# A change to a kernel

A Trainium2 kernel in raw Bass. Each change is traced through the code before it is run; then its result is given, and at the end why.

## The inputs

From the reference program:

~~~python
D_MODEL = 2048
BATCH = 1
SEQ = 256
DEPTH = 2
CHUNK = 64
Q_BLOCK = 128
N_MIXERS = 2
N_MLA_LAYERS = (DEPTH + 1) // 2
N_FOX_LAYERS = DEPTH // 2
MLA_HEADS = 16
MLA_Q_LORA = 512
MLA_KV_LORA = 512
MLA_NOPE_DIM = 128
MLA_ROPE_DIM = 64
MLA_V_DIM = 128
ROPE_THETA = 10000.0
FOX_HEADS = 16
FOX_HEAD_DIM = D_MODEL // FOX_HEADS
D_FF = -(-8 * D_MODEL // (3 * 256)) * 256
DEEPNORM_ALPHA = (2 * DEPTH) ** 0.25
DEEPNORM_BETA = (8 * DEPTH) ** -0.25
LN_EPS = 1e-5
RMS_EPS = 1e-6
kernel_name = "hybrid_mla_fox_deepnorm_adaln_trunk"
~~~

The reference program's inputs, by name, type and shape:

~~~text
x: float32 [1, 256, 2048]
c: float32 [1, 2048]
positions: int32 [1, 256]
ada_w: float32 [2, 2048, 12288]
ada_b: float32 [2, 12288]
ln1_g: float32 [2, 2048]
ln1_b: float32 [2, 2048]
ln2_g: float32 [2, 2048]
ln2_b: float32 [2, 2048]
ffn_w1: float32 [2, 2048, 5632]
ffn_w3: float32 [2, 2048, 5632]
ffn_w2: float32 [2, 5632, 2048]
mla_w_down: float32 [1, 2048, 1088]
mla_q_norm: float32 [1, 512]
mla_w_uq: float32 [1, 512, 3072]
mla_kv_norm: float32 [1, 512]
mla_w_uk: float32 [1, 512, 2048]
mla_w_uv: float32 [1, 512, 2048]
mla_w_o: float32 [1, 2048, 2048]
fox_w_in: float32 [1, 2048, 6160]
fox_b_f: float32 [1, 16]
fox_w_o: float32 [1, 2048, 2048]
~~~

## The kernel

This version passes the check below. Parts that the changes do not touch are left out, as marked.

~~~python
from contextlib import ExitStack
import numpy as np
import concourse.bass as bass
from concourse import mybir
F32 = mybir.dt.float32
F32R = mybir.dt.float32r
I32 = mybir.dt.int32
ALU = mybir.AluOpType
ACT = mybir.ActivationFunctionType
P = 128
D = 2048
S = 256
# ... lines 13 to 16 left out
H = 16
DH = 128
LORA = 512
LC = LORA // P
ROPE = 64
RH = ROPE // 2
# ... lines 23 to 36 left out
MODS = 6
SH_A, SC_A, G_A, SH_F, SC_F, G_F = range(MODS)
# ... lines 39 to 41 left out
GROUPS = 4
HG = H // GROUPS
QB = HG * QH // 2
# ... lines 45 to 47 left out
FOX_GROUP = 3 * KC // UC
PROJ = (GROUPS * MLA_GROUP, GROUPS * FOX_GROUP)
GROUP_UNITS = (MLA_GROUP, FOX_GROUP)
TICKS = H + 3
PAIRS = KC // UC
FIRST_OUT = 2 * PAIRS - 2
SPLIT = 4
END = 8
STASH = END - RING
OUT_PIECES = 4
ON_PE = 2
FOX_F = PAIRS + 1
FOX_CUM = 2 * PAIRS + 3
TWIN = 32
TOTAL = sum(PROJ) + 1 + 2 * (4 * PAIRS + 3 * D_FF // P * 4 // UC)
LAST_DOWN = TOTAL - 4 * FF_PASSES[-1] * 4 // UC
ADA_HEAD = 2 * KC
ADA_ORDER = ([(0, q, c) for c in range(KC) for q in (SC_A, SH_A)]
             + [(0, G_A, c) for c in range(KC)]
             + [(0, q, c) for c in range(KC) for q in (SC_F, SH_F)]
             + [(l, q, c) for l, q in ((0, G_F), (1, SC_A), (1, SH_A),
                                       (1, G_A), (1, SC_F), (1, SH_F), (1, G_F)) for c in range(KC)])
LATE_C = KC - UC
ADA_EARLY = ADA_HEAD + KC + 2 * LATE_C
ADA_WIDE_UNTIL = 55
ADA_GATE_UNTIL = 60
ADA_LOW_UNTIL = 80
def ada_slots():
    slots = []
    for n in range(len(ADA_ORDER)):
        if n < ADA_HEAD:
            slots.append(n % 7)
        elif n < ADA_WIDE_UNTIL:
            slots.append((2, 0, 1, 7, 8)[(n - ADA_HEAD) % 5])
        elif n < ADA_GATE_UNTIL:
            slots.append((2, 0, 1)[(n - ADA_WIDE_UNTIL) % 3])
        elif n < ADA_LOW_UNTIL:
            slots.append((9, 10, 1, 0)[(n - ADA_GATE_UNTIL) % 4])
        else:
            slots.append(n % 2)
    return slots
ADA_SLOT = ada_slots()
def ada_loads(n):
    return sum(s == ADA_SLOT[n] for m, s in enumerate(ADA_SLOT[:n + 1]) if m != ADA_HEAD - 1)
def ada_slot_free(n):
    return max((m + 1 for m in range(n) if ADA_SLOT[m] == ADA_SLOT[n]), default=0)
def ada_last(slot):
    return 1 + max(n for n, s in enumerate(ADA_SLOT) if s == slot)
def ada_end(layer, part):
    return 1 + max(n for n, (l, q, c) in enumerate(ADA_ORDER) if (l, q) == (layer, part))
class Place:
    def __init__(self):
        self.unit = self.pe = self.block = self.turn = self.turn_act = self.step = self.ada = 0
# ... lines 101 to 112 stand in the diff
def one_ada(i):
    return i % 4 == 2 and i < H
GATE_TICK = H // 2 + 1
def two_pi_parts():
    left, parts = 2 * np.pi, []
    for _ in range(4):
        e = int(np.floor(np.log2(left)))
        piece = np.floor(left / 2.0 ** (e - 7)) * 2.0 ** (e - 7)
        parts.append(float(piece))
        left -= piece
    return parts + [float(np.float32(left))]
def trunk(nc, A, rows, out):
    x_d = A["x"][0].rearrange("(t p) d -> p t d", p=P)
    out_d = out[0].rearrange("(t p) d -> p t d", p=P)
    base = -(-nc.sbuf_base // 32) * 32
    at = [base]
    def place_at(name, shape, dt, offset):
        return nc.alloc_sbuf_tensor_at(name, shape, dt, offset=offset)
    def new(name, shape, dt=F32):
        here = at[0]
        at[0] += -(-int(np.prod(shape[1:])) * 4 // 32) * 32
        return place_at(name, shape, dt, here)
    KB = 1024
    a0 = at[0]
    hT_hi = new("hT_hi", [P, KC, S], F32R)
    hT_lo = new("hT_lo", [P, KC, S], F32R)
    h32 = place_at("h32", [P, KC, S], F32, a0)
    down_w = place_at("down_w", [P, DOWN_SLOTS, DOWN], F32, a0 + 16 * KB)
    end_hi = place_at("end_hi", [P, STASH, UNIT], F32R, a0)
    end_lo = place_at("end_lo", [P, STASH, UNIT], F32R, a0 + 16 * KB)
    ada_wide = place_at("ada_wide", [P, 2, 2 * D], F32, a0)[:, :, D:2 * D]
    b0 = at[0]
    at[0] += 48 * KB
    ada_head = place_at("ada_head", [P, 4, D], F32, b0)
    ada_low = place_at("ada_low", [P, 2, D], F32, b0)
    qlT_hi = place_at("qlT_hi", [P, LC, S], F32R, b0)
    qlT_lo = place_at("qlT_lo", [P, LC, S], F32R, b0 + 4 * KB)
    kvT_hi = place_at("kvT_hi", [P, LC, S], F32R, b0 + 8 * KB)
    kvT_lo = place_at("kvT_lo", [P, LC, S], F32R, b0 + 12 * KB)
    mla_q = place_at("mla_q", [P, 2, T, HG * QH], F32, b0 + 16 * KB)
    kpe = place_at("kpe", [P, T, 2, P], F32, b0 + 44 * KB)
    cos = place_at("cos", [P, T, 2, RH], F32, b0 + 46 * KB)
    sin = place_at("sin", [P, T, 2, RH], F32, b0 + 46 * KB + KB // 2)
    mla_k = place_at("mla_k", [P, 2, T, NB], F32, b0 + 28 * KB)
    mla_v = place_at("mla_v", [P, 2, T, NB], F32, b0 + 36 * KB)
    lat = place_at("lat", [P, 2, T, LORA], F32, b0 + 36 * KB)
    early_o_hi = place_at("early_o_hi", [P, H - HG, S], F32R, b0)
    early_o_lo = place_at("early_o_lo", [P, H - HG, S], F32R, b0 + 12 * KB)
    fox_q = place_at("fox_q", [P, 2, T, NB], F32, b0 + 24 * KB)
    fox_k = place_at("fox_k", [P, 2, T, NB], F32, b0 + 32 * KB)
    fox_v = place_at("fox_v", [P, 2, T, NB], F32, b0 + 40 * KB)
    uT_hi = place_at("uT_hi", [P, U_CHUNKS, S], F32R, b0)
    uT_lo = place_at("uT_lo", [P, U_CHUNKS, S], F32R, b0 + 24 * KB)
# ... lines 166 to 172 left out
    p_sb = place_at("p_sb", [P, 2, 3 * P], F32, c0 + 8 * KB)
    pT = place_at("pT", [P, 2, 3 * P], F32, c0 + 11 * KB)
# ... lines 175 to 187 left out
    rope_t = place_at("rope_t", [P, 4, T * HG * RH], F32, d0)
# ... lines 189 to 219 left out
    nmax = new("nmax", [P, 2, 2])
    psums = new("psums", [P, 2, 2])
# ... lines 222 to 240 left out
    def o_chunk(layer, h):
        if layer == 0 or h >= H - HG:
            return hT_hi[:, h, :], hT_lo[:, h, :]
        return early_o_hi[:, h, :], early_o_lo[:, h, :]
    with ExitStack() as ctx:
        ps = ctx.enter_context(nc.psum_tensor("ps", [P, 8, NB], F32))
# ... lines 247 to 298 left out
        gate_turn_ready = sem("gate_turn_ready")
# ... lines 300 to 309 left out
        qp_copied = sem("qp_copied")
        scored = sem("scored")
        masked = sem("masked")
        exp_done = sem("exp_done")
# ... lines 314 to 316 left out
        pT_copied = sem("pT_copied")
        pv_done = sem("pv_done")
        o_hi = sem("o_hi")
        o_lo = sem("o_lo")
# ... lines 321 to 342 left out
        def _(sp):
# ... lines 344 to 366 left out
            def load_out(layer, w):
# ... lines 368 to 370 left out
                for n in range(2 * PAIRS, 4 * PAIRS):
                    if n == 2 * PAIRS + RING:
                        load_ln(2 * layer, ("ln1_g", "ln1_b"), layer, o_lo, H * (layer + 1))
# ... lines 374 to 459 left out
        def _(act):
# ... lines 461 to 496 left out
            def evict(dst, scale=1.0):
                act.wait_ge(units_used, pl.pe)
                p = 2 * (pl.block % 2)
                for t in range(T):
                    ins = nc.scalar.activation(dst(t), ps[:, p + t, :][:, 0:dst(t).shape[-1]], ACT.Copy,
                                               scale=scale if isinstance(scale, float) else scale(t))
                free_pair(ins)
            def turn_affine(first):
                act.wait_ge(turned, pl.turn + 1)
                act.wait_ge(turned_out, pl.turn - 1)
                for c in range(UC):
# ... lines 508 to 510 left out
                    ins = nc.scalar.activation(o, i, ACT.Identity, scale=gcol[:, 0, n:n + 1],
                                               bias=gcol[:, 1, n:n + 1])
# ... lines 513 to 515 left out
            def half_affine(first, half):
# ... lines 517 to 519 left out
                for c in range(UC * half, UC * (half + 1)):
# ... lines 521 to 523 left out
                    ins = nc.scalar.activation(o, i, ACT.Identity, scale=gcol[:, 0, n:n + 1],
                                               bias=gcol[:, 1, n:n + 1])
# ... lines 526 to 537 left out
            def turn_gain(dst, b, gain):
                act.wait_ge(turned, pl.turn + 1)
                for c in range(UC):
                    n = UC * b + c
                    ins = nc.scalar.activation(dst[:, n, :], ps[:, 4 + pl.turn % 2, c * S:(c + 1) * S],
                                               ACT.Copy, scale=nrm_col[:, gain + n:gain + n + 1])
# ... lines 544 to 546 left out
            def normalise(k, t, a, b):
                act.wait_ge(nmean_ready, T * k + t + 1)
                nc.scalar.activation(xa[:, t, a:b], xa[:, t, a:b], ACT.Identity, scale=rstd[:, t:t + 1],
                                     bias=nmean[:, t:t + 1]).then_inc(norm_act, 1)
# ... lines 551 to 585 left out
            def norm_out():
# ... lines 587 to 595 left out
                nc.scalar.activation(diag, ident[:, :], ACT.Copy, scale=rstd[:, 1:2]).then_inc(diag_ready, 1)
                for k in range(ON_PE):
                    n = OUT_PIECES - ON_PE + k
                    act.wait_ge(piece_summed, k + 1)
                    x = xa[:, 1, n * NB:(n + 1) * NB]
                    nc.scalar.activation(x, ps[:, 4 + k, :], ACT.Copy).then_inc(piece_out, 1)
                    act.wait_ge(piece_out, k + 1)
                    act.dma_start(out_d[:, 1, n * NB:(n + 1) * NB], x).then_inc(out_done, 16)
            def proj_done(layer, k):
                g, r = divmod(k, GROUP_UNITS[layer])
                if layer == 0 and r % 2 == 1:
                    b = r // 2
                    if b < 2:
                        if g >= 2:
                            act.wait_ge(qk_turned, (g - 1) * HG)
                        evict(lambda t: mla_q[:, g % 2, t, b * QB:(b + 1) * QB],
                              lambda t: lat_rstd[:, t:t + 1])
                    else:
                        if g >= 2 and b == 3:
                            act.wait_ge(pv_done, (g - 1) * HG)
                        dst = (mla_k, mla_v)[b - 2]
                        evict(lambda t: dst[:, g % 2, t, :], lambda t: lat_rstd[:, 2 + t:3 + t])
                if layer == 1 and r % PAIRS == PAIRS - 1:
                    b = r // PAIRS
                    if g >= 2:
                        act.wait_ge(qk_turned if b < 2 else pv_done, H + (g - 1) * HG)
                    dst = (fox_q, fox_k, fox_v)[b]
                    evict(lambda t: dst[:, g % 2, t, :])
            def gate_out(layer, q):
                act.wait_ge(ada_done, ada_end(layer, q))
                act.dma_start(rows[pl.gate].rearrange("(c p) -> p c", p=P), mod[:, layer * MODS + q, :],
                              allow_slow_non_contiguous=True).then_inc(gate_row, 16)
                pl.gate += 1
            def gate_in():
                act.wait_ge(gate_row, 16 * pl.gate)
                act.dma_start(gate[:, :], rows[pl.gate - 1].partition_broadcast(P)).then_inc(gate_copied, 16)
            def attention(layer):
                rotary = layer == 0
                done = [GROUP_UNITS[layer]]
                def gap(n):
                    for _ in range(n):
                        units(1)
                        if done[0] < PROJ[layer]:
                            proj_done(layer, done[0])
                        done[0] += 1
                def scale_p(g):
                    act.wait_ge(inv_ready, g + 1)
                    for t, a, b in ((0, 0, P), (1, P, 3 * P)):
                        ins = nc.scalar.activation(p_sb[:, g % 2, a:b], p_sb[:, g % 2, a:b], ACT.Copy,
                                                   scale=pinv[:, g % 2, t:t + 1])
                    ins.then_inc(p_scaled, 1)
                def o_high(i):
                    act.wait_ge(pv_done, H * layer + i + 1)
                    if layer == 0 and i == H // 2:
                        act.wait_ge(ada_done, ada_last(7))
# ... lines 651 to 669 stand in the diff
                                             ).then_inc(gate_turn_ready, 1)
                        act.wait_ge(gate_turn_ready, 1)
                        act.dma_start(rows[pl.gate].rearrange("(c p) -> c p", p=P), gate_turn[:, :]
                                      ).then_inc(gate_row, 16)
                        pl.gate += 1
                    if i < H and i % 2 == 0 and rotary:
                        act.wait_ge(qp_turned, i // 2 + 1)
                        if i >= 4:
# ... lines 678 to 684 stand in the diff
                        for t, a, b in ((0, 0, P), (1, P, 3 * P)):
                            ins = nc.scalar.activation(p_sb[:, m % 2, a:b], p_sb[:, m % 2, a:b], ACT.Exp,
# ... lines 687 to 693 stand in the diff
                        if m >= 2:
# ... lines 695 to 708 stand in the diff
            def ffn(l):
                units(PAIRS - SPLIT if l > 0 else PAIRS - SPLIT - 1)
                for n, nb in enumerate(FF_PASSES):
                    for i in range(nb):
                        silu = silu_of(n, i)
                        if (n, i) == (0, 1):
                            act.wait_ge(xa_updated, 2 * l + 1)
                        if (n, i) != (0, 0):
                            units(PAIRS)
                        act.wait_ge(units_used, pl.pe)
                        pair = pl.block % 2
                        act.wait_ge(pair_read[1 - pair], pair_uses(pl.block, 1 - pair))
                        for t in range(T):
                            ins = nc.scalar.activation(silu[:, t, :], ps[:, 2 * pair + t, :], ACT.Silu)
                        free_pair(ins)
                        if i > 0:
                            if l == 0:
                                act.wait_ge(ada_done, max(ada_last(9), ada_last(10)))
                            for b in range(2):
                                turn_plain(uT_hi, (i - 1) * 4 + UC * b)
                        units(1 if (l, n, i) == (0, 0, 0) else PAIRS)
                        if (n, i) == (0, nb - 2):
                            gate_out(l, G_F)
                        pl.block += 1
                    units(2)
                    for b in range(2):
                        turn_plain(uT_hi, (nb - 1) * 4 + UC * b)
                    if n == 0:
                        gate_in()
                    units(4 * 4 * nb // UC - 2 - ends(l) * (n == len(FF_PASSES) - 1))
                    pl.block += 4
            act.wait_ge(c_in, 16)
            nc.scalar.activation(c_bc[0:1, :], c_bc[0:1, :], ACT.Silu).then_inc(c_active, 1)
            act.wait_ge(c_spread, D // NB)
            for n in range(D // NB):
                ins = nc.scalar.activation(c_bc[:, n * NB:(n + 1) * NB], ps[:, n, :], ACT.Copy)
            ins.then_inc(c_ready, 1)
            act.wait_ge(angles, 1)
            for twin in range(2):
                nc.scalar.activation(sin[:, :, twin, :], ang[:, 4, :, :], ACT.Sin)
                ins = nc.scalar.activation(cos[:, :, twin, :], ang[:, 5, :, :], ACT.Sin)
            ins.then_inc(sincos, 1)
            for c in range(KC):
                act.wait_ge(x_turned, c + 1)
                if c == KC - 1:
                    load_sqrt()
                act.wait_ge(ada_done, 2 * c + 2)
                nc.scalar.activation(h32[:, c, :], ps[:, 4 + c % 2, 0:S], ACT.Identity,
                                     scale=mod[:, SC_A, c:c + 1], bias=mod[:, SH_A, c:c + 1]
                                     ).then_inc(h_ready, 1)
            def lat_copy(which):
                act.wait_ge(lat_ready, which + 1)
                nc.scalar.activation(lat[:, which, 0, :], ps[:, 2 * which, :], ACT.Copy).then_inc(lat_act, 1)
            def lat_squares(which):
                act.wait_ge(lat_dve, which + 1)
                for t in range(T):
                    ins = nc.scalar.activation(squares[:, 2 * which + t, :], lat[:, which, t, :], ACT.Square,
                                               accum_out=ssq[:, 2 * which + t:2 * which + t + 1])
# ... lines 767 to 804 left out
            for k in range(PAIRS, FOX_GROUP):
                units(1)
                proj_done(1, k)
                if k == FOX_F:
                    pl.turn += 1
                    act.wait_ge(logf_in, 1)
                    nc.scalar.activation(logf[:, 1, :, :], logf[:, 0, :, :], ACT.Exp, scale=-1.0
# ... lines 812 to 821 left out
        def _(dve):
# ... lines 823 to 856 left out
            def ada(n=1):
                for _ in range(n):
                    if pl.ada == len(ADA_ORDER):
                        return
                    l, q, c = ADA_ORDER[pl.ada]
                    q += l * MODS
                    w = ada_buffer(pl.ada)
                    if pl.ada == ADA_HEAD - 1:
                        dve.wait_ge(ada_first_half, 16)
                        nc.vector.tensor_tensor_reduce(w[:, 0:D // 2], w[:, 0:D // 2], c_bc[:, 0:D // 2], 1.0,
                                                       adab_col[:, q, c:c + 1], ALU.mult, ALU.add,
                                                       mod[:, q, c:c + 1]).then_inc(ada_half_done, 1)
                        dve.wait_ge(ada_other_half, 16)
                        dve.wait_ge(ada_half_done, 1)
                        nc.vector.tensor_tensor_reduce(w[:, D // 2:D], w[:, D // 2:D], c_bc[:, D // 2:D], 1.0,
                                                       mod[:, q, c:c + 1], ALU.mult, ALU.add,
                                                       mod[:, q, c:c + 1]).then_inc(ada_done, 1)
                        pl.ada += 1
                        continue
                    dve.wait_ge(ada_in[ADA_SLOT[pl.ada]], 16 * ada_loads(pl.ada))
                    nc.vector.tensor_tensor_reduce(w, w, c_bc[:, :], 1.0, adab_col[:, q, c:c + 1],
                                                   ALU.mult, ALU.add, mod[:, q, c:c + 1]
                                                   ).then_inc(ada_done, 1)
                    pl.ada += 1
            def units_with_ada(n, spare=0):
                for k in range(n):
                    units(1)
                    if pl.pe % 3 == 0 and k < n - spare:
                        ada()
# ... lines 886 to 963 left out
            def affine_cols(part, layer, to_layer, sh, sc, a=0, b=KC):
# ... lines 965 to 967 left out
                else:
                    dve.wait_ge(ada_done, max(ada_end(to_layer, sh), ada_end(to_layer, sc)))
# ... lines 970 to 1019 left out
            def norm_turn(k, columns):
# ... lines 1021 to 1046 left out
                if k == 0:
# ... lines 1048 to 1051 left out
                    ada()
                    for _ in range(2 * UC - 1):
                        units(1)
                        ada()
# ... lines 1056 to 1118 left out
                                                    scalar=ALPHA, in1=xa[:, t, :], op0=ALU.mult,
                                                    op1=ALU.add))
            def rope(x0, x1, cs, sn, t0, t1, t2, t3):
                mark(nc.vector.tensor_tensor(t0, x0, cs, ALU.mult))
                mark(nc.vector.tensor_tensor(t1, x1, sn, ALU.mult))
                mark(nc.vector.tensor_tensor(t2, x0, sn, ALU.mult))
                mark(nc.vector.tensor_tensor(t3, x1, cs, ALU.mult))
                own()
                return t0, t1, t2, t3
            def rope_keys():
                x0, x1 = (ps[:, 6:8, n * RH:(n + 1) * RH] for n in range(2))
                parts = [rope_t[:, n, 0:T * RH].rearrange("p (t f) -> p t f", t=T) for n in range(4)]
                t0, t1, t2, t3 = rope(x0, x1, cos[:, :, 0, :], sin[:, :, 0, :], *parts)
                for twin in range(2):
                    o = twin * RH
                    mark(nc.vector.tensor_tensor(kpe[:, :, twin, o:o + RH], t0, t1, ALU.subtract))
                    ins = nc.vector.tensor_tensor(kpe[:, :, twin, ROPE + o:ROPE + o + RH], t2, t3, ALU.add)
                ins.then_inc(q_roped, 1)
            def rope_queries(g):
                q2 = mla_q[:, g % 2, :, :].rearrange("p t (b e) -> p t b e", b=2)
                x0, x1 = (q2[:, :, :, 2 * DH + n * ROPE:2 * DH + (n + 1) * ROPE] for n in range(2))
                cs, sn = (x[:, :, :, :].rearrange("p t h f -> p t (h f)").unsqueeze(2).to_broadcast(
                    [P, T, 2, ROPE]) for x in (cos, sin))
                parts = [rope_t[:, n, :].rearrange("p (t b f) -> p t b f", t=T, b=2) for n in range(4)]
                t0, t1, t2, t3 = rope(x0, x1, cs, sn, *parts)
                mark(nc.vector.tensor_tensor(x0, t0, t1, ALU.subtract))
                nc.vector.tensor_tensor(x1, t2, t3, ALU.add).then_inc(q_roped, 1)
                dve.wait_ge(q_roped, g + 2)
                own()
            def proj_done(layer, k):
                g, r = divmod(k, GROUP_UNITS[layer])
                if layer == 0:
                    pl.block += r % 2
                    if r == 5:
                        pair = pl.block % 2
                        dve.wait_ge(pair_read[1 - pair], pair_uses(pl.block - 1, 1 - pair))
                        dve.wait_ge(pair_read[pair], pair_uses(pl.block - 1, pair))
                        rope_queries(g)
                else:
                    pl.block += r % PAIRS == PAIRS - 1
            def attention(layer, scale, mask):
                done = [GROUP_UNITS[layer]]
                def gap(n):
                    for _ in range(n):
                        units(1)
                        if done[0] < PROJ[layer]:
                            proj_done(layer, done[0])
                        done[0] += 1
                def o_low(i):
                    dve.wait_ge(o_hi, H * layer + i + 1)
                    if layer == 0 and i == H // 2:
                        dve.wait_ge(ada_done, ada_last(8))
                    hi, lo = o_chunk(layer, i)
# ... lines 1172 to 1184 stand in the diff
                        for t, a, b in ((0, 0, P), (1, P, 3 * P)):
                            ins = nc.vector.tensor_tensor_reduce(
# ... lines 1187 to 1202 stand in the diff
                pl.gate += 1
                for b in range(2):
                    pl.pe += 1
                    residual(b, True, layer == 0)
                    ahead()
                for k in range(PAIRS):
                    units(1)
                    if layer == 0 and k % 2 == 1:
                        ada()
                residual(2, True, layer == 0)
                for k in range(PAIRS - SPLIT):
                    units(1)
                    if layer == 0 and k == 0 and pl.ada < ADA_EARLY:
                        ada()
            def ffn(l):
                if l > 0:
                    units(PAIRS - SPLIT - T)
                for n, nb in enumerate(FF_PASSES):
                    last = n == len(FF_PASSES) - 1
                    for i in range(nb):
                        if (l, n, i) == (0, 0, 1):
                            own()
                            for t in range(T):
                                units(2)
                                scale_b(t)
                            units_with_ada(PAIRS - 2 * T)
                        elif (n, i) != (0, 0):
                            units_with_ada(PAIRS)
                        pl.block += 1
                        if i > 0:
                            for b in range(2):
                                turn_plain(uT_hi, uT_lo, (i - 1) * 4 + UC * b)
                        if (l, n, i) == (0, 0, 0):
                            units(1)
                        else:
                            units_with_ada(PAIRS, 2)
                        dve.wait_ge(units_used, pl.pe)
                        pair = pl.block % 2
                        dve.wait_ge(pair_read[1 - pair], pair_uses(pl.block, 1 - pair))
                        for t in range(T):
                            ins = nc.vector.tensor_tensor(u[:, t, :], silu_of(n, i)[:, t, :],
                                                          ps[:, 2 * pair + t, :], ALU.mult)
                        ins.then_inc(pair_read[pair], 1)
                        pl.block += 1
                    units(2)
                    for b in range(2):
                        turn_plain(uT_hi, uT_lo, (nb - 1) * 4 + UC * b)
                    if n == 0:
                        pl.gate += 1
                    for j in range(3 + (not last)):
                        units_with_ada(4 * nb // UC - (2 if j == 0 else 0))
                        residual(j, last)
                    if last:
# ... lines 1256 to 1262 left out
            ada(4)
# ... lines 1264 to 1285 left out
            ada(ADA_HEAD - 4)
# ... lines 1287 to 1308 left out
            for k in range(MLA_GROUP):
                units(1)
                proj_done(0, k)
                if k == MLA_GROUP - 1:
                    ada()
# ... lines 1314 to 1316 left out
            ada(max(0, ADA_EARLY - pl.ada))
            norm_turn(0, (0, 0, 0, SH_F, SC_F))
            ffn(0)
            ada(max(0, ada_end(1, SH_A) - pl.ada))
# ... lines 1321 to 1358 left out
            for k in range(FOX_F + 1, FOX_GROUP):
                units(1)
                if k % 4 == 3 and pl.ada < ada_end(1, SH_F):
                    ada()
# ... lines 1363 to 1380 left out
            ada(max(0, ada_end(1, SH_F) - pl.ada))
            norm_turn(2, (0, 1, 1, SH_F, SC_F))
            ffn(1)
            norm_out()
            assert pl.unit == total and pl.ada == len(ADA_ORDER)
        @block.tensor
        def _(pe):
# ... lines 1388 to 1500 left out
                        pe.wait_ge(norm_act, 4 * k + 4)
                    if m < 2:
                        turn_second(m)
                    if m == 1:
                        low(3)
                pl.unit += SPLIT
                if k > 0:
                    for m in range(SPLIT, PAIRS):
                        if m < SPLIT + 2:
                            turn_second(m - 2)
                        pe.wait_ge(turned_out, first + m + 1)
                        product(m, KC, hT_hi, hT_lo)
                    return
                def both(m):
                    return [(hT_hi[:, UC * m + c, :], hT_lo[:, UC * m + c, :]) for c in range(UC)]
                pair_free(pl.block + 1)
                for m in range(SPLIT):
                    unit((pl.block + 1) % 2, NB, both(m), m == 0, False)
                    if m < 2:
                        turn_second(2 + m)
                for m in range(SPLIT, PAIRS):
                    pe.wait_ge(turned_out, first + m + 1)
                    unit(pl.block % 2, NB, both(m), False, m == PAIRS - 1)
                    unit((pl.block + 1) % 2, NB, both(m), False, m == PAIRS - 1)
                pl.block += 2
            def projection(layer, k):
                g, r = divmod(k, GROUP_UNITS[layer])
                if layer == 1:
                    product(r % PAIRS, KC, hT_hi, hT_lo)
                elif r < 4:
                    product(r % 2, LC, qlT_hi, qlT_lo, QB)
                else:
                    product(r % 2, LC, kvT_hi, kvT_lo)
            def out_product(layer, m):
                b, j = out_unit(m)
                if j == 0:
                    pair_free(pl.block + b)
                pe.wait_ge(o_lo, H * layer + UC * (j + 1))
                unit((pl.block + b) % 2, NB, [o_chunk(layer, UC * j + c) for c in range(UC)],
                     j == 0, j == PAIRS - 1)
            def attention(layer, q_tile, qpe_tile, k_tile, v_tile):
                rotary = qpe_tile is not None
                done = [GROUP_UNITS[layer]]
                def gap(n):
                    for _ in range(n):
                        if done[0] < PROJ[layer]:
                            projection(layer, done[0])
                        else:
                            out_product(layer, done[0] - PROJ[layer])
                        done[0] += 1
                def evicted(h, n):
                    for pair in range(2):
                        pe.wait_ge(pair_read[pair], pair_uses(first_block + h // HG * blocks + n, pair))
# ... lines 1554 to 1560 stand in the diff
                        if i >= 1:
                            pe.wait_ge(qk_copied, g)
                        else:
                            pe.wait_ge(turned_out, pl.turn)
                        for n, tile in enumerate((q_tile, k_tile)):
                            for t in range(T):
# ... lines 1567 to 1586 stand in the diff
                        if rotary:
                            pe.wait_ge(qp_copied, m // 2 + 1)
                        if i >= 2:
                            pe.wait_ge(masked, m)
                        if not rotary:
                            nc.tensor.matmul(ps[:, 5, 0:3 * P], pick[:, i - 1:i].to_broadcast([P, P]),
                                             cum[:, :], start=True, stop=False)
                        for t, a, n in ((0, 0, P), (1, P, S)):
                            o = ps[:, 5, a:a + n]
                            q = slice(t * P, (t + 1) * P)
                            ins = nc.tensor.matmul(o, qkT[:, m % 2, q], qkT[:, m % 2, S:S + n],
                                                   start=rotary, stop=not rotary and t == T - 1)
                            if rotary:
# ... lines 1600 to 1631 stand in the diff
                pl.block += 2
                parts = [[o_chunk(layer, UC * j + c) for c in range(UC)] for j in range(PAIRS)]
                for b in range(2):
                    pair_free(pl.block)
                    for j in range(PAIRS - SPLIT * b):
                        unit(pl.block % 2, NB, parts[j], j == 0, j == PAIRS - 1)
                    if b == 0:
                        pl.block += 1
                split_end(parts[PAIRS - SPLIT:], 2 * layer)
            def ffn(l):
                def turn_u():
                    pair = 1 - pl.block % 2
                    pe.wait_ge(pair_read[pair], pair_uses(pl.block, pair))
                    for b in range(2):
                        turn(lambda t, c: u[:, t, c * P:(c + 1) * P], UC * b)
                for n, nb in enumerate(FF_PASSES):
                    for i in range(nb):
                        if (n, i) == (0, 0):
                            norm_turn(2 * l)
                        else:
                            for j in range(PAIRS):
                                product(j, KC, hT_hi, hT_lo)
                        if i > 0:
                            pair = pl.block % 2
                            pe.wait_ge(pair_read[pair], pair_uses(pl.block, pair))
                            for b in range(2):
                                turn(lambda t, c: u[:, t, c * P:(c + 1) * P], UC * b)
                        if (l, n, i) != (0, 0, 0):
                            for j in range(PAIRS):
                                product(j, KC, hT_hi, hT_lo)
                    for b in range(4):
                        count = 4 * nb // UC
                        end = ends(l) if n == len(FF_PASSES) - 1 and b == 3 else 0
                        for j in range(count - end):
                            if b == 0 and j == 0:
                                pe.wait_ge(turned_out, pl.turn)
                            if b == 0 and j == 2:
                                turn_u()
                                u_turned = pl.turn
                            if b == 0 and j == (4 * nb - 4) // UC:
                                pe.wait_ge(turned_out, u_turned)
                            product(j, 4 * nb, uT_hi, uT_lo)
                        if end:
                            split_end([[(uT_hi[:, UC * j + c, :], uT_lo[:, UC * j + c, :])
                                        for c in range(UC)] for j in range(count - end, count)], 2 * l + 1)
            pe.wait_ge(ones_ready, 1)
            pe.wait_ge(c_active, 1)
            for n in range(D // NB):
                nc.tensor.matmul(ps[:, n, :], ones[:, :], c_bc[0:1, n * NB:(n + 1) * NB],
                                 start=True, stop=True).then_inc(c_spread, 1)
            pe.wait_ge(consts, n_consts)
            pe.wait_ge(x_in, 16)
            pe.wait_ge(c_ready, 1)
# ... lines 1685 to 1734 left out
            def local(tile):
                return lambda t, h: tile[:, (h // HG) % 2, t, (h % HG) * DH:(h % HG + 1) * DH]
            def mla_part(h, t, o):
                o += (h % HG) // 2 * QB
                return mla_q[:, (h // HG) % 2, t, o:o + DH]
# ... lines 1740 to 1798 left out
def kernel(**inputs):
# ... lines 1800 to 1808 left out
    rotary = heads[..., DH:].reshape(1, LORA, H // 2, 2, RH, 2).transpose(0, 1, 2, 5, 3, 4)
    arrays["mla_w_uq"] = pack(np.concatenate(
        [heads[..., :DH].reshape(1, LORA, H // 2, 2 * DH), rotary.reshape(1, LORA, H // 2, 2 * ROPE)],
# ... lines 1812 to 1833 left out
~~~

## The check

Each version is built for the chip and then run in the instruction-level simulator with its race detector on. The run must end, and the outputs must be finite and agree with the reference within bounds. A version can fail by a data race, a semaphore race, a deadlock, NaN or inf, wrong values, a read of memory that it has not written, or a refusal by the build. The simulator fills memory that was never written with NaN and refuses most reads of bytes that still belong to an earlier tile.

## Change 1, to the kernel above

~~~diff
--- before.py
+++ after.py
@@ -101,12 +101,8 @@
         self.gate = self.halves = self.norm = 0
 def pair_uses(block, pair):
     return (block + 1 - pair) // 2
-def tick_gaps(layer, i):
-    if i < H - HG:
-        return (1, 1, 0, 0) if layer == 0 else (2, 2, 2, 0)
-    if i < TICKS - 1:
-        return 1, 1, 0, 0
-    return 1, 0, 0, 1
+def tick_units(layer, i):
+    return 6 if layer == 1 and i < H - HG else 2
 def out_unit(m):
     j, b = divmod(m, 2)
     return b, j
@@ -651,19 +647,15 @@
                     nc.scalar.activation(o_chunk(layer, i)[0], ps[:, 7, 0:S], ACT.Copy
                                          ).then_inc(o_hi, 1)
                 for i in range(TICKS):
-                    gaps = tick_gaps(layer, i)
                     g = H * layer + i
-                    if i >= 4:
-                        o_high(i - 4)
-                    if 2 <= i <= H + 1:
-                        scale_p(g - 2)
                     if i < H:
                         act.wait_ge(qk_turned, g + 1)
                         if g >= 2:
                             act.wait_ge(scored, g - 1)
                         nc.scalar.activation(qkT[:, g % 2, :], ps[:, 4, :], ACT.Copy
                                              ).then_inc(qk_copied, 1)
-                    gap(gaps[0])
+                    if i >= 3:
+                        o_high(i - 3)
                     if rotary and i == GATE_TICK:
                         act.wait_ge(gate_turned, 1)
                         nc.scalar.activation(gate_turn[:, :], ps[0:KC, 7, S:S + P], ACT.Copy
@@ -678,7 +670,6 @@
                             act.wait_ge(scored, i - 2)
                         nc.scalar.activation(qpT[:, i // 2 % 2, :], ps[:, 7, S:2 * S], ACT.Copy
                                              ).then_inc(qp_copied, 1)
-                    gap(gaps[1])
                     if 1 <= i <= H:
                         m = g - 1
                         act.wait_ge(masked, m + 1)
@@ -687,7 +678,6 @@
                                                        bias=nmax[:, m % 2, t:t + 1], scale=-1.0,
                                                        accum_out=psums[:, m % 2, t:t + 1])
                         ins.then_inc(exp_done, 1)
-                    gap(gaps[2])
                     if 2 <= i <= H + 1:
                         m = g - 2
                         act.wait_ge(p_turned, m + 1)
@@ -695,14 +685,16 @@
                             act.wait_ge(pv_done, m - 1)
                         nc.scalar.activation(pT[:, m % 2, :], ps[:, 6, 0:3 * P], ACT.Copy
                                              ).then_inc(pT_copied, 1)
+                    gap(1)
+                    if 1 <= i <= H:
+                        scale_p(g - 1)
+                    gap(tick_units(layer, i) - 1)
                     if i == H // 2:
                         if layer == 1:
                             gate_out(layer, G_A)
                     if i == H:
                         act.wait_ge(ada_done, ada_last(2))
                         gate_in()
-                o_high(H - 1)
-                gap(gaps[3])
             def w_o():
                 units(2 + 2 * PAIRS - SPLIT)
                 pl.block += 4
@@ -1172,13 +1164,9 @@
                     nc.vector.tensor_tensor(lo, ps[:, 7, 0:S], hi.bitcast(F32), ALU.subtract
                                             ).then_inc(o_lo, 1)
                 for i in range(TICKS):
-                    gaps = tick_gaps(layer, i)
                     g = H * layer + i
-                    if i >= 4:
-                        o_low(i - 4)
-                    if layer == 0 or pl.ada < ada_end(1, SH_F):
-                        ada()
-                    gap(gaps[0])
+                    if i >= 3:
+                        o_low(i - 3)
                     if 1 <= i <= H:
                         m = g - 1
                         dve.wait_ge(scored, m + 1)
@@ -1187,16 +1175,16 @@
                                 p_sb[:, m % 2, a:b], ps[:, 5, a:b], mask[:, a:b], -scale,
                                 3.0e38, ALU.add, ALU.min, nmax[:, m % 2, t:t + 1])
                         ins.then_inc(masked, 1)
-                    if layer == 0 and i < TICKS - 1 or layer == 1 and one_ada(i) and pl.ada < ada_end(1, SH_F):
+                    if layer == 0 or pl.ada < ada_end(1, SH_F):
                         ada()
-                    gap(gaps[1])
-                    gap(gaps[2])
                     if 1 <= i <= H:
                         m = g - 1
                         dve.wait_ge(exp_done, m + 1)
                         nc.vector.reciprocal(pinv[:, m % 2, :], psums[:, m % 2, :]).then_inc(inv_ready, 1)
-                o_low(H - 1)
-                gap(gaps[3])
+                    gap(1)
+                    if layer == 0 and i < TICKS - 1 or layer == 1 and one_ada(i) and pl.ada < ada_end(1, SH_F):
+                        ada()
+                    gap(tick_units(layer, i) - 1)
                 if layer == 0:
                     ada()
             def w_o(layer):
@@ -1554,7 +1542,6 @@
                 blocks = 4 if rotary else 3
                 first_block = pl.block - blocks
                 for i in range(TICKS):
-                    gaps = tick_gaps(layer, i)
                     g = H * layer + i
                     if i < H:
                         evicted(i, blocks - 1)
@@ -1567,20 +1554,36 @@
                                 o = n * S + t * P
                                 ins = nc.tensor.transpose(ps[:, 4, o:o + P], tile(t, i), ident[:, :])
                         ins.then_inc(qk_turned, 1)
-                    gap(gaps[0])
                     if rotary and i == GATE_TICK:
                         pe.wait_ge(ada_done, ada_end(0, G_A))
                         pe.wait_ge(o_lo, i - 3)
+                        pe.wait_ge(qp_copied, i // 2 + 1)
                         nc.tensor.transpose(ps[0:KC, 7, S:S + P], mod[:, G_A, :], ident[:, :]
                                             ).then_inc(gate_turned, 1)
+                    if rotary and i == GATE_TICK + 1:
+                        pe.wait_ge(gate_turn_ready, 1)
                     if rotary and i < H and i % 2 == 0:
                         pe.wait_ge(q_roped, 2 + i // HG)
                         if i >= 4:
                             pe.wait_ge(o_lo, i - 3)
+                        if i >= 2:
+                            pe.wait_ge(qp_copied, i // 2)
                         for t in range(T):
                             ins = nc.tensor.transpose(ps[:, 7, S + t * P:S + (t + 1) * P],
                                                       qpe_tile(t, i), ident[:, :])
                         ins.then_inc(qp_turned, 1)
+                    if i >= 3:
+                        m = g - 3
+                        evicted(i - 3, blocks)
+                        pe.wait_ge(pT_copied, m + 1)
+                        if i >= 4:
+                            pe.wait_ge(o_lo, m)
+                        if rotary:
+                            pe.wait_ge(qp_copied, min((i + 1) // 2, H // 2))
+                        nc.tensor.matmul(ps[:, 7, 0:S], v_tile(0, i - 3), pT[:, m % 2, 0:S],
+                                         start=True, stop=False)
+                        nc.tensor.matmul(ps[:, 7, P:S], v_tile(1, i - 3), pT[:, m % 2, S:3 * P],
+                                         start=False, stop=True).then_inc(pv_done, 1)
                     if 1 <= i <= H:
                         m = g - 1
                         pe.wait_ge(qk_copied, m + 1)
@@ -1600,32 +1603,16 @@
                                 ins = nc.tensor.matmul(o, qpT[:, m // 2 % 2, q], kpT[:, m % 2, 0:n],
                                                        start=False, stop=True)
                         ins.then_inc(scored, 1)
-                    gap(gaps[1])
                     if 2 <= i <= H + 1:
                         m = g - 2
                         pe.wait_ge(p_scaled, m + 1)
-                        if i >= 3:
+                        if m > H * layer:
                             pe.wait_ge(pT_copied, m)
                         for n in range(3):
                             ins = nc.tensor.transpose(ps[:, 6, n * P:(n + 1) * P],
                                                       p_sb[:, m % 2, n * P:(n + 1) * P], ident[:, :])
                         ins.then_inc(p_turned, 1)
-                    gap(gaps[2])
-                    if i >= 3:
-                        m = g - 3
-                        evicted(i - 3, blocks)
-                        pe.wait_ge(pT_copied, m + 1)
-                        if i >= 4:
-                            pe.wait_ge(o_lo, m)
-                        if rotary and i < H:
-                            pe.wait_ge(qp_copied, i // 2 + 1)
-                        if rotary and i == GATE_TICK:
-                            pe.wait_ge(gate_turn_ready, 1)
-                        nc.tensor.matmul(ps[:, 7, 0:S], v_tile(0, i - 3), pT[:, m % 2, 0:S],
-                                         start=True, stop=False)
-                        nc.tensor.matmul(ps[:, 7, P:S], v_tile(1, i - 3), pT[:, m % 2, S:3 * P],
-                                         start=False, stop=True).then_inc(pv_done, 1)
-                    gap(gaps[3])
+                    gap(tick_units(layer, i))
             def w_o(layer):
                 out_product(layer, FIRST_OUT)
                 out_product(layer, FIRST_OUT + 1)
~~~

### Trace

1. Hunks in order.
 - `tick_gaps` becomes `tick_units`: 6 for layer 1 with i < 12, else 2.
 - ACT tick: `o_high(i-3)` now follows the `qkT` copy; `scale_p` runs on head g-1 after `gap(1)`. The tail `o_high(H-1)` goes. This touches banks 4, 6, 7, `p_sb`, `pT`, `qpT`.
 - DVE tick: `o_low(i-3)`, mask, `ada`, reciprocal, `gap(1)`, second `ada`, rest. The tail `o_low(H-1)` goes.
 - PE tick: PV moves ahead of the scores and all units go to the end. New or altered waits are on `qp_copied`, `gate_turn_ready` and `pT_copied`.

2. Unit totals. Layer 0 had (1,1,0,0), or (1,0,0,1) at the last tick, so 2; now 2. Layer 1 had 2+2+2 = 6 for i < 12, then 2; now 6 and 2. Projections of layer 0 start at unit 8 of 32 and end with tick 11 (8+24 = 32). All three engines count alike.

3. Head coverage with TICKS = 19. Scores take i = 1..16, p transposes 2..17, PV 3..18 (heads 0..15). `o_high(i-3)` and `o_low(i-3)` also take i = 3..18, heads 0..15, so the removed tails lose no head.

4. Does the chain close on itself? At tick i, PV needs `pT_copied` for head i-3, which ACT does at tick i-1. Scores of head i-1 need `qk_copied` g and `masked` m, both from tick i-1. The p transposes of head i-2 need `p_scaled`, which is `scale_p` at tick i-1, fed by `inv_ready` of tick i-1. ACT then waits `pv_done` for head i-3, issued this tick before the scores. DVE waits `o_hi`, then `scored`. For i = 4: PE turns qk 4, qp, PV 1, scores 3, transposes 2, each needing only tick 3. No cycle appears.

5. Can ACT's `gap(1)` before `scale_p` block? No eviction falls there; the weight split in `units` waits `units_used` for a PE unit of the same tick. PE reaches that after the transposes of head i-2, whose scale belongs to tick i-1. DVE produces `inv_ready` before its own `gap(1)`. The bodies of `units` are left out. The printed waits give no cycle.

6. Bank 7, the qp half. The old PV waited `qp_copied` i//2+1; the new one waits `min((i + 1) // 2, H // 2)`. At i = 4 the transpose just issued is number 3 and the wait asks for only 2. Does PV write bank 7 while ACT copies number 3? ACT's tick 4 runs `o_high(1)` first, and that waits `pv_done` 2, which is PV of tick 4. The qp copy comes later in ACT's queue, so it follows PV. At i = 5, PV asks for 3, covering it. At i = 18 the cap is 8, equal to the eight copies made. The smaller count is what avoids a cycle here, and the ordering holds.

7. Bank 7, the next PE writes. A qp transpose at i = 6 waits `o_lo` 3 (heads 0..2 read) and `qp_copied` 3. PV at tick i waits `o_lo` m, so head m-1 has been read by DVE, and by ACT before that. `start=True` clears bits over the bank, but the qp transpose is complete by PE order and accumulates nothing more. The two PV matmuls remain adjacent.

8. Gate tick 9. PE waits `ada_done` 48 before PV and scores, while DVE's tick 9 adas sit behind `o_low(6)` and the mask. Is 48 reached earlier? DVE has 32 from the head, 1 at `k == MLA_GROUP - 1`, and 2 in each of ticks 0..8: 51. That suffices. `qp_copied` is asked for 5, delivered at tick 8. ACT's gate copy follows `o_high(6)`, hence PV, and PE at tick 10 waits `gate_turn_ready` before touching the bank. `gate_row` is handled as before.

9. ACT and DVE both reading bank 7. After `o_hi`, DVE's `o_low(i-3)` reads columns 0:S, while ACT may go on to copy S:2S on even ticks, or the gate block at tick 9. Formerly the PE wait on `o_lo` before the transposes ordered the pair; now DVE's read is for a later head. The waits before the copy are `qp_turned` and `scored` i-2, and neither covers this DVE read. The addresses are disjoint and both are reads, so no value can depend on order in a memory-race sense. The Trainium skill's PSUM page says that reads against reads on one bank and quadrant collide on silicon. Whether the check counts that pair as a conflict is not shown. This stays an open risk.

10. Earlier writes of O. `o_high(8)` and `o_low(8)` now run at tick 11 and write hT chunk 8, shared with ada slots 7 and 8. `ada_last(7)` = 51 and `ada_last(8)` = 52; DVE has 33+22 = 55 after tick 10. Both waits are met without DVE's tick 11. In layer 1, head 12 is written to hT at tick 15, after the last hT projection at tick 11.

11. Double buffers.
 - `p_sb[m%2]`: DVE's mask of head g-1 waits `scored` g, and PE issued the transposes of head g-3 before those scores. The TensorE page has matmuls complete in program order.
 - `scale_p(g-1)` follows Exp through `exp_done`, reciprocal and `inv_ready`, so same-engine visibility is covered.
 - `pT[m%2]` waits `pv_done` m-1, head m-2, delivered at PE tick i-1.
 - `psums` and `nmax` of head m-2 are consumed by tick i-1.
 - `qkT` waits `scored` g-1; `qpT` waits `scored` i-2.
 - Bank 6: `m > H*layer` is the same condition as i >= 3.

12. Projection overwrites. Group 2 of `mla_q` is evicted in ticks 4..7 with `qk_turned` 4, given at tick 3. `mla_v` at unit 23, tick 7, needs `pv_done` 4, given at tick 6. Fox values at tick 7 need `pv_done` 20, again from tick 6. `q_roped` 3, needed at tick 4, is produced in tick 2's second gap. The out products at tick 18 use j = 6 and need `o_lo` 14, from tick 16.

13. Weighing. No deadlock, missing head or unordered write shows in the printed lines. The riskiest new access is PV into bank 7 with the fresh qp transpose uncopied; `act.wait_ge(pv_done, H * layer + i + 1)` in `o_high`, ahead of the qp copy, closes it. The remaining doubt is the read-against-read overlap in bank 7, which would be reported as a bank conflict if it is counted. A pass is the likelier forecast.

Verdict before the run: it passes the check (chance of passing: 68 in 100).

### Result

The version failed with a data race.

~~~text
PsumBankConflict: PSUM bank conflict (core 0): DVE READ(ps) and the earlier Activation READ(ps) both use PSUM bank 7, partitions 0-31, and nothing orders them: the earlier instruction is Activation instruction #103 and engine DVE is only synchronized with Activation instructions through #102.
Prior Instruction I-2254 : ACT Activation wait:S[scored]>=2 out=[dt.float32@qpT_79_set:[[512, 128], [1, 256]]] in=[dt.float32@ps_set+3840:[[4096, 128], [1, 256]], 0, 1, 0] func=ActivationFunctionType.Copy  update:S[qp_copied]++1
Current Instruction I-5483 : DVE TensorTensor wait:S[o_hi]>=2 out=[dt.float32r@hT_lo_50_set+256:[[4096, 128], [1, 256]]] in=[dt.float32@ps_set+3584:[[4096, 128], [1, 256]], dt.float32@hT_hi_49_set+256:[[4096, 128], [1, 256]]] op=AluOpType.subtract  update:S[o_lo]++1
~~~

## Trying a fix

Step 9 found it: at tick 4, Activation #103, the `qpT` copy with `scored` 2, and `o_low(1)`, waiting `o_hi` 2, both read bank 7. ACT must wait for `o_lo` i-2 before that copy and before the gate copy of tick 9, which has the same gap.

~~~diff
--- before.py
+++ after.py
@@ -659,4 +659,5 @@
                     if rotary and i == GATE_TICK:
                         act.wait_ge(gate_turned, 1)
+                        act.wait_ge(o_lo, i - 2)
                         nc.scalar.activation(gate_turn[:, :], ps[0:KC, 7, S:S + P], ACT.Copy
                                              ).then_inc(gate_turn_ready, 1)
@@ -669,4 +670,5 @@
                         if i >= 4:
                             act.wait_ge(scored, i - 2)
+                            act.wait_ge(o_lo, i - 2)
                         nc.scalar.activation(qpT[:, i // 2 % 2, :], ps[:, 7, S:2 * S], ACT.Copy
                                              ).then_inc(qp_copied, 1)
~~~

After `o_low(i-3)` the count of `o_lo` is i-2, so both ACT copies follow the DVE read. DVE reaches that read with `o_hi` of this tick and only work of earlier ticks, and the next `o_lo` needs a later `o_hi`, so neither a cycle nor a semaphore race should arise. The left-out loads behind `ada` might add a dependence, and a later bank conflict may have been hidden; both look less likely than a pass. Chance of passing: 82 in 100.

The patched version passed the check.

The pass confirms that no reported conflict or deadlock is left with both waits in place; the patched version was not run on a chip. Neither wait was tested alone, so the gate hunk is not proven separately. The patch cures the fault and gives up only the overlap of ACT's two bank 7 copies with DVE's read of the same tick. The printed lines show no further place to mend.

## Why change 1 failed

The deciding rule is in the message and in the Trainium skill's PSUM page: two engines may not use one bank and quadrant at once, reads and disjoint columns included. That page measured wrong read data and error 1004, so a run on a chip would be harmed if the two reads overlap.

In the kernel before the change, tick 4 handled head 0, whose read the transposes' wait for `o_lo` i-3 covered. `o_low(1)` came in tick 5, and its `o_hi` followed the tick-4 copy in ACT's stream.

The trace in hindsight. Step 9 found the very pair, then left it as "an open risk" with "no value can depend on order in a memory-race sense". That is false by the page it cites: colliding readers mostly get wrong data, read against read included. "Whether the check counts that pair as a conflict is not shown" was true before the run, since the check's text does not name PSUM banks; the result shows that it reports such a pair, as a data race.

Step 13 then ranked the step 6 write hazard as the riskiest access and forecast a pass. Step 9 had already shown rightly that neither of the copy's own waits covers DVE's read. At i = 4 the transposes' wait for `o_lo` i-3 = 1 covers head 0 only, while `o_low(i - 3)` reads head 1, so the pair was unordered and should have decided the forecast.

Step 8 passed the gate copy after ordering it only against PE's writes. At tick 9 `o_low(6)` is complete only at `o_lo` 7, and no wait there asked for it. This second instance rests on the code, as no run reported it; the patched version closes it too.

Step 12 has a slip that changes nothing: `mla_q` of group 2 is evicted at units 17 and 19, in ticks 4 and 5, and ticks 6 and 7 evict `mla_k` and `mla_v`.

To carry over. When a change moves a PSUM access beside another engine's access of the same bank and quadrant, recount which head each semaphore wait covers, and treat an unordered pair there as a fault, reads against reads and disjoint columns included.
